# A change to a kernel

A Trainium2 kernel in raw Bass. Each change is traced through the code before it is run; then its result is given, and at the end why.

## The inputs

From the reference program:

~~~python
D_MODEL = 2048
BATCH = 1
SEQ = 256
DEPTH = 1
DA_HEADS = 4
DA_HD = 64
DA_W = DA_HEADS * 2 * DA_HD
SW_HEADS = 8
SW_KV = 2
SW_HD = 64
WINDOW = 128
SW_QW = SW_HEADS * SW_HD
SW_KW = SW_KV * SW_HD
MB_HEADS = 8
MB_HD = 64
MB_W = MB_HEADS * MB_HD
MB_BLOCK = 256
MB_TOPK = 3
MB_CHUNK = 32
Q_BLOCK = 128
N_BUCKETS = 32
MAX_DIST = 128
N_ATT_HEADS = DA_HEADS + SW_HEADS + MB_HEADS
N_BRANCH = 3
IN_W = 3 * DA_W + SW_QW + 2 * SW_KW + 3 * MB_W + N_BRANCH * D_MODEL
D_FF = 5632
CONV_W = 3
EPS = 1e-6
DEPTH_2 = 2
SB_HEADS = 8
SB_HEAD_DIM = 128
SB_WIDTH = SB_HEADS * SB_HEAD_DIM
POOL_WINDOWS = (2, 4, 8, 16)
POOL_GROUPS = len(POOL_WINDOWS)
POOL_WIDTH = D_MODEL - SB_WIDTH
POOL_GROUP_DIM = POOL_WIDTH // POOL_GROUPS
MIX_WIDTH = SB_WIDTH + POOL_WIDTH
EVEN_IN = 4 * SB_WIDTH + 2 * POOL_WIDTH
BLOCK_Q = 128
RWKV_HEAD_DIM = 64
RWKV_HEADS = D_MODEL // RWKV_HEAD_DIM
DECAY_LORA = 96
ICLR_LORA = 96
GN_EPS = 64e-5
L2_EPS = 1e-12
LN_EPS = 1e-5
N_EVEN = (DEPTH_2 + 1) // 2
def setup_inputs(seed=0):
    out = dict(first_inputs(seed))
    for name, value in second_inputs(seed + 1).items():
        if name != "x":
            out[name + "_2"] = value
    return out
def setup_inputs(seed=0):
    import zlib
    import numpy as np
    out = dict(_drawn_inputs(seed))
    spreads = {}
    factors = {'diff_subln_g': 3.129,
     'sinks': 5.254,
     'post_mix_g': 2.949,
     'pre_ffn_g': 3.091,
     'post_ffn_g': 4.315,
     'conv_b': 2.994,
     'od_w1_2': 8.0,
     'od_w2_2': 8.0,
     'od_a0_2': 7.562,
     'od_k_k_2': 23.03,
     'od_k_a_2': 4.981,
     'od_gn_w_2': 6.75,
     'od_gn_b_2': 25.304}
    for name, (base, spread) in spreads.items():
        noise = np.random.default_rng([zlib.crc32(name.encode()), seed]).standard_normal(out[name].shape)
        drawn = base * np.exp(spread * noise) if base else spread * noise
        out[name] = __import__('jax').numpy.asarray(drawn.astype(out[name].dtype))
    for name, factor in factors.items():
        out[name] = (out[name] * factor).astype(out[name].dtype)
    return out
~~~

## The kernel

This version passes the check below. Parts that the changes do not touch are left out, as marked.

~~~python
import math
from contextlib import ExitStack
import numpy as np
import concourse.bass as bass
from concourse import mybir
F32 = mybir.dt.float32
F32R = mybir.dt.float32r
ALU = mybir.AluOpType
ACT = mybir.ActivationFunctionType
AX = mybir.AxisListType
D = 2048
KT = D // 128
S = 256
# ... lines 14 to 20 left out
N_BUCKETS = 32
# ... lines 22 to 26 left out
def bucket_rows():
# ... lines 28 to 30 left out
    half = N_BUCKETS // 2
    nf = np.maximum(n, 1).astype(np.float32)
    large = half + (np.log(nf / np.float32(half)) / np.float32(math.log(MAX_DIST / half))
                    * np.float32(N_BUCKETS - half)).astype(np.int32)
    bucket = np.where(n < half, n, np.minimum(large, N_BUCKETS - 1))
# ... lines 36 to 41 left out
def constant_tables():
# ... lines 43 to 58 left out
    t["before"] = (r[:, None] < r[None, :]).astype(np.float32)
    q, m = r[:, None] % 64, r[None, :64]
    for k in range(6):
        a, b = q >> k, m >> k
        lower = (a == b + 1) & (b % 2 == 0)
        t[f"level{k}"] = (lower if k else (b == a + 1) & (a % 2 == 0)).astype(np.float32)
# ... lines 65 to 92 left out
def build(nc, a, segments="ABCD"):
# ... lines 94 to 141 left out
    def width_of(g):
        j, p, _ = chunk_of(g)
        return 0 if j is None else j.weights(p)[3]
# ... lines 145 to 153 left out
    def load_weights(sp):
        for j in jobs:
# ... lines 156 to 162 left out
            if not j.looped:
                for p in range(j.panels):
                    for c in range(j.chunks):
                        if j.name == "odd_out" and p == 0 and c == 2:
                            group_loads(sp)
                            await_step(sp, "prep_vec", "bonus_sum", GROUPS - 1)
                            await_step(sp, "prep_pe", "turn3", GROUPS - 1)
                        if j.name == "odd_out" and p == 1 and c == 0:
                            await_step(sp, "post_pool", "out", GROUPS - 3)
# ... lines 172 to 203 left out
    def split_units(eng, high, j, first, count, i=None):
        for m in range(first + AHEAD, first + AHEAD + count):
            n = 2 * j.g0 + m
            if i is None:
# ... lines 208 to 210 left out
                if high:
                    split_high(eng, n, n, w, 16 * (n // 8 + 1))
                else:
                    split_low(eng, n, n, w)
            else:
                per = j.looped * j.chunks
                last = j.g0 + (j.panels // j.looped - 1) * per + m // 2
                if not width_of(last):
                    raise ValueError("a looped job cannot end the stream")
                if high:
                    split_high(eng, i * (2 * per) + n, n, PANEL, i * (4 * per) + 16 * (n // 8 + 1))
                else:
                    split_low(eng, i * (2 * per) + n, n, PANEL)
    def splits(eng, high, j, g_rel, count, i=None):
        split_units(eng, high, j, 2 * g_rel, 2 * count, i)
    def split_early(eng, high):
        n = 2 * plan["odd_out"].g0 + AHEAD
        if high:
            split_high(eng, n, n, PANEL, 16 * (n // 8 + 1))
        else:
            split_low(eng, n, n, PANEL)
    def split_begin(eng, high, n):
        if high:
            split_high(eng, n, n, width_of(n // 2), 16)
        else:
            split_low(eng, n, n, width_of(n // 2))
    def panel_products(pe, j, p_static, g, P, ready=None, each=None):
# ... lines 238 to 241 left out
        for c in range(j.chunks):
            hi, lo, k0 = j.stationary(p_static, c)
            for half in range(2):
                n = (2 * (j.g0 + (p_static if isinstance(p_static, int) else p_static[1]) * j.chunks + c) + half) % 4
                pe.wait_ge(sem("w_low_made"), g * 2 + (2 * c + half + 1))
                for k in (2 * half, 2 * half + 1):
                    if ready is not None:
# ... lines 249 to 258 left out
            if each is not None:
                each(c)
    def evacuate(act, j, p_static, g_end, out, free=None, f=ACT.Copy, scale=None):
        width = j.weights(p_static)[3]
        par = (j.p0 + (p_static if isinstance(p_static, int) else p_static[1])) % 2
        if free is not None:
            free()
        act.wait_ge(sem("w_used"), g_end * 2)
        for t in range(2):
            if scale is None:
# ... lines 269 to 272 left out
    def run_pe(pe, j, ready_first=None, between=None, each=None):
        if not j.looped:
            for p in range(j.panels):
                r = ready_first if p == 0 else None
                panel_products(pe, j, p, j.g0 + p * j.chunks, j.p0 + p, r,
                               None if each is None else (lambda p: lambda c: each(p * j.chunks + c))(p))
# ... lines 279 to 281 left out
        if ready_first is not None:
# ... lines 283 to 287 left out
    def chunk_splits(eng, high, j, c, lead):
        if lead and c < 4:
            split_units(eng, high, j, 2 * c, 1)
            lead(c)
            split_units(eng, high, j, 2 * c + 1, 1)
        else:
            splits(eng, high, j, c, 1)
    def run_act(act, j, out, free=None, post=None, each=None, f=lambda p: ACT.Copy, scale=None, lead=None, begun=0):
        if not j.looped:
            for p in range(j.panels):
# ... lines 298 to 302 left out
                evacuate(act, j, p, j.g0 + (p + 1) * j.chunks, lambda t: out(p, t),
                         None if free is None else lambda: free(p), f(p), scale)
                if post:
                    post(p)
            return
        per = j.looped * j.chunks
        with act.Fori(0, j.panels // j.looped) as i:
            for q in range(j.looped):
                splits(act, True, j, q * j.chunks, j.chunks, i)
                evacuate(act, j, (i, q), i * per + (j.g0 + (q + 1) * j.chunks),
                         lambda t: out((i, q), t), None if free is None else lambda: free((i, q)), scale=scale)
                if post:
                    post((i, q))
    def run_vec(vec, j, post=None, each=None, lead=None, begun=0):
        if not j.looped:
            for p in range(j.panels):
# ... lines 319 to 323 left out
                if post:
                    post(p)
            return
        with vec.Fori(0, j.panels // j.looped) as i:
            for q in range(j.looped):
                splits(vec, False, j, q * j.chunks, j.chunks, i)
                if post:
                    post((i, q))
# ... lines 332 to 354 left out
    def turn_high(act, turn, out, scale=None, pairs=None):
        for n in pairs or range(turn.tiles // 2):
# ... lines 357 to 359 left out
            if scale is None or scale(2 * n) is None:
# ... lines 361 to 366 left out
    def turn_low(vec, turn, hi, lo, scale=None, pairs=None):
        for n in pairs or range(turn.tiles // 2):
# ... lines 369 to 371 left out
            if scale is None or scale(2 * n) is None:
# ... lines 373 to 383 left out
    def turned_ready(pe, turn):
        def ready(c, k):
            if c is None:
# ... lines 387 to 669 left out
    def a_act(act):
# ... lines 671 to 734 left out
        def gate(p):
# ... lines 736 to 738 left out
            act.activation(GA[:, :, col:col + PANEL], GA[:, :, col:col + PANEL], ACT.Sigmoid)
# ... lines 740 to 746 left out
        act.preload_act_table_set("sqrt_and_others")
        run_act_squares(act, plan["mix_out"], 16, JK, "mix")
        root_act(act, RT_mix)
    def a_vec(vec):
# ... lines 751 to 810 left out
        for i in range(NP + 3):
# ... lines 812 to 820 left out
            if 1 <= i <= NP:
                n = i - 1
                vec.wait_ge(sem("probs"), n + 1)
                sums = small[:, 64 + 4 * n:68 + 4 * n]
                vec.reciprocal(sums, sums).then_inc(sem("a_vec"), 1)
# ... lines 826 to 892 left out
        run_vec(vec, jb, mix, each=diff_turned)
# ... lines 894 to 898 left out
    def panel_squares(act, j, p, col, junk, name):
        par = (j.p0 + p) % 2
        last = p == j.panels - 1
        act.wait_ge(sem("w_used"), 2 * (j.g0 + (p + 1) * j.chunks))
        for t in range(2):
            if not last:
# ... lines 905 to 909 left out
            if last:
                op.then_inc(sem(name + "_squared"), 1)
        if not last:
            op.then_inc(sem("acc_free"), 1)
    def panel_gains(vec, j, p, y, row, name):
        par = (j.p0 + p) % 2
        last = p == j.panels - 1
        vec.wait_ge(sem("w_used"), 2 * (j.g0 + (p + 1) * j.chunks))
        for t in (1, 0) if last else (0, 1):
            if last and t == 0:
# ... lines 920 to 939 left out
    def run_vec_gains(vec, j, y, row, name, loaded, begun=0):
# ... lines 941 to 981 left out
    last = {"A": ("mix_added", 8), "B": ("ffn_added", 8), "C": ("even_normed", 8), "D": ("odd_normed", 4)}
# ... lines 983 to 1015 left out
        def turn_up(i, q, first=False):
# ... lines 1017 to 1044 left out
    def b_act(act):
# ... lines 1046 to 1116 left out
        act.preload_act_table_set("sqrt_and_others")
# ... lines 1118 to 1134 left out
        def panel(i, q, first=0, count=4):
# ... lines 1136 to 1216 left out
    before = at("c_before", [128, 128], F32, PH + 116)
# ... lines 1218 to 1238 left out
    def c_pool(gp):
# ... lines 1240 to 1249 left out
        gp.dma_start(before[:, :], table("before")).then_inc(sem("c_loaded"), 16)
# ... lines 1251 to 1260 left out
    def c_pe(pe):
# ... lines 1262 to 1332 left out
        def each(c):
# ... lines 1334 to 1336 left out
            for step, first in ((scores, STICK_AT), (logs, STICK_AT + 2), (values, STICK_AT + 4)):
                if head_at(c, first) is not None:
# ... lines 1339 to 1347 left out
    def c_act(act):
# ... lines 1349 to 1367 left out
        def each(c):
            if c % 4 == 0 and c // 4 in (1, 2, 5):
                act.preload_act_table_set("natural_log_exp_and_others")
            for step, first in ((softplus, STICK_AT + 1), (weights, STICK_AT + 3)):
                if head_at(c, first) is not None:
# ... lines 1373 to 1376 left out
        act.preload_act_table_set("sqrt_and_others")
        splits(act, True, plan["even_out"], 0, 16)
        norm_act(act, 0)
    def c_vec(vec):
# ... lines 1381 to 1398 left out
        mask = before[:, :].unsqueeze(1).to_broadcast([128, 2, 128])
# ... lines 1400 to 1431 left out
        def each(c):
# ... lines 1433 to 1435 left out
            for step, first in ((softplus, STICK_AT + 1), (gated_head, STICK_AT + 5)):
                if head_at(c, first) is not None:
# ... lines 1438 to 1474 left out
    GW = 256
    GROUPS = D // GW
# ... lines 1477 to 1488 left out
    TEMPS = [[at(f"d_t{8 * e + i}", [128, 2, GW], F32, (64, 16)[e] + 2 * i) for i in range(8)] for e in range(2)]
# ... lines 1490 to 1510 left out
    both = d_tables[:, 7 * 64:9 * 64]
# ... lines 1512 to 1514 left out
    OT = at("d_gated", [128, 2, D], F32, PH + 80)
    OH = [at(f"d_o_high{c}", [128, 4, S], F32R, PH + x) for c, x in enumerate((16, 42, 58, 0))]
    OL = [at(f"d_o_low{c}", [128, 4, S], F32R, PH + x) for c, x in enumerate((20, 46, 62, 4))]
    LE = at("d_even_rows", [128, 2, D], F32, PH + 96)
    LD = at("d_norm_rows", [128, 2, D], F32, PH + 80)
    x_kept2 = dram("x_kept2", [S, D])
    XKEPT2 = x_kept2.rearrange("(t p) d -> p t d", p=128)
    kept = dram("rkvg", [4, S, D])
    C = math.exp(-0.5)
    if "D" in segments:
        for n, (name, w) in enumerate((("r", "od_w_r_2"), ("k", "od_w_k_2"), ("v", "od_w_v_2"), ("g", "od_w_g_2"))):
            wv = kview(a[w][0])
            add_job("odd_" + name, (lambda wv: lambda p: (wv, 0, PANEL * p, PANEL))(wv), 4, 4,
                    (lambda n: lambda p, c: (dh[n % 2], dl[n % 2], 4 * c))(n), 0)
        w_oo = kview(a["od_w_o_2"][0])
        add_job("odd_out", lambda p: (w_oo, 0, PANEL * p, PANEL), 4, 4, lambda p, c: (OH[c], OL[c], 0), 0)
# ... lines 1531 to 1541 stand in the diff
        "level_act": [f"{k}T{t}" for k in range(1, 6) for t in range(2)],
        "first_vec": ["0T0", "0X0", "0T1", "0X1"],
        "level_vec": [
            x for k in range(1, 6) for x in (f"{k}Y0", f"{k}Y1", *((f"{k}X0", f"{k}X1") if k < 5 else ()))],
        "state_pe": ["r0", "w", "xq", "s", "p1", "p2", "o0", "ru"],
        "state_act": ["r0", "w", "xq", "o0"],
        "state_vec": ["u1", "g1", "rx13", "g2", "rx2", "u2", "u3", "o0", "o1"],
        "post_act": ["squares", "root"],
        "post_vec": ["sum", "mean", "centre", "var", "eps", "inverse", "norm"],
        "post_pool": ["bonus", "gain", "bias", "with_bonus", "out"],
    }
    def mark(section, step, n):
        return n * len(STEPS[section]) + (STEPS[section].index(step) + 1)
    def await_step(eng, section, step, n):
        eng.wait_ge(sem(section), mark(section, step, n))
    def by_head(x):
        return x[:, :, :].rearrange("p t (h e) -> p (t h) e", e=64)
# ... lines 1559 to 1563 left out
    def group_rows(sp, n):
# ... lines 1565 to 1570 left out
        if n >= 2:
            await_step(sp, "prep_pe", "lora", n - 2)
        for k, name in enumerate(("od_w2_2", "od_a2_2")):
            load(W2[n % 2][:, k, :], a[name][0][:, cols], "group")
        if n >= 2:
            await_step(sp, "prep_vec", "bonus_sum", n - 2)
# ... lines 1577 to 1580 left out
        if n >= 3:
            await_step(sp, "post_pool", "out", n - 3)
# ... lines 1583 to 1595 left out
    def group_loads(sp):
# ... lines 1597 to 1599 left out
        for n in range(GROUPS):
# ... lines 1601 to 1603 left out
    def loaded(eng, n):
        eng.wait_ge(sem(f"group_loaded{n % 3}"), 16 * 9 * (n // 3 + 1))
    def values_loaded(eng, n):
        eng.wait_ge(sem(f"values_loaded{n % 3}"), 16 * 4 * (n // 3 + 1))
    def prep_pe(pe, n, part):
        tk, tw, ta, tq, tr, te, tn, tb = TEMPS[min(n, 1)]
        par = n % 2
        if part == 1:
            loaded(pe, n)
            if n >= 1:
                await_step(pe, "score_vec", "11", n - 1)
            for i in range(2):
                for t in range(2):
                    mm = pe.matmul(PS[6 + i][:, GW * t:GW * t + GW], TH[:, i, 128 * t:128 * t + 128], W2[n % 2][:, i, :],
                                   start=True, stop=True)
            mm.then_inc(sem("prep_pe"), 1)
        if part == 2:
            await_step(pe, "prep_act", "sigmoids", n)
            for t in range(2):
                pe.matmul(PS[6][:, GW * t:GW * t + GW], centred[:, :], tw[:, t, :], start=True, stop=True)
            for p in range(2):
                for t in range(2):
# ... lines 1626 to 1637 stand in the diff
                for q, src in enumerate((AQ[par], tr, NEG_B[par], KH[par])):
                    tr_ = pe.transpose(PS[6 + j % 2][:, 128 * q:128 * q + 128], src[:, t, 128 * p:128 * p + 128],
                                       ident[:, :])
                tr_.then_inc(sem("prep_pe"), 1)
    def prep_act(act, n, part):
        tk, tw, ta, tq, tr, te, tn, tb = TEMPS[min(n, 1)]
# ... lines 1644 to 1671 stand in the diff
        tk, tw, ta, tq, tr, te, tn, tb = TEMPS[min(n, 1)]
        par = n % 2
        inc = lambda op: op.then_inc(sem("prep_pool"), 1)
        r, k, v, g = RKVG[n % 3]
# ... lines 1676 to 1691 stand in the diff
    def prep_vec(vec, n, part):
        tk, tw, ta, tq, tr, te, tn, tb = TEMPS[min(n, 1)]
        par = n % 2
        inc = lambda op: op.then_inc(sem("prep_vec"), 1)
        r, k, v, g = RKVG[n % 3]
        sq, inv = DSM[:, n % 3, 0:8], DSM[:, n % 3, 0:8]
        if part == 1:
            await_step(vec, "prep_pe", "lora", n)
            for i, dst in enumerate((tw, ta)):
                inc(vec.tensor_tensor(dst[:, :, :], PS[6 + i][:, :].rearrange("p (t n) -> p t n", t=2), row(n, W0 + i),
                                      ALU.add))
# ... lines 1703 to 1733 stand in the diff
        par = n % 2
        if part == 0:
            await_step(pe, "prep_act", "turned3", n)
        elif n >= 2:
            await_step(pe, "state_vec", "o1", n - 2)
        for p in range(2):
            for kind in range(2):
                for b in range(2):
                    for h in range(2):
                        f = FR[par][64 * h:64 * h + 64, 2 * part + p, :].rearrange("e (q s) -> e q s", q=4)
                        s = slice(64 * b, 64 * b + 64)
                        c = 256 * p + 128 * kind
                        mm = pe.matmul(PS[6 - 2 * part + h][s, c:c + 128], f[:, 2 + kind, s], f[:, 0:2, s],
                                       start=True, stop=True)
        mm.then_inc(sem("score_pe"), 1)
    def score_vec(vec, n, part):
        if n >= 2 and part == 0:
            await_step(vec, "state_pe", "o0", n - 2)
        await_step(vec, "score_pe", str(part), n)
        for h in range(2):
            vec.tensor_tensor(MBK[n % 2][:, :, part, h:4:2, :],
                              PS[6 - 2 * part + h][:, :].rearrange("x (p k m) -> x k p m", p=2, k=2),
                              both[:, :].unsqueeze(1).unsqueeze(1).to_broadcast([128, 2, 2, 128]), ALU.mult
                              ).then_inc(sem("score_vec"), 1)
# ... lines 1758 to 1761 left out
    def level_pe(pe, n, k, stage):
        if k == 0:
            return
        for t in range(2):
            x = T0[t] if k == 1 else XT[n % 2][t]
            if stage == "Y":
                await_step(pe, "level_vec" if k > 1 else "first_vec", f"{k - 1}X{t}", n)
                if k == 1 and n >= 1:
                    await_step(pe, "level_act", f"5T{t}", n - 1)
            else:
                await_step(pe, "level_vec", f"{k}Y{t}", n)
            for h in range(4):
                for b in range(2):
                    s = slice(64 * b, 64 * b + 64)
                    if stage == "Y":
# ... lines 1777 to 1780 left out
            op.then_inc(sem("level_pe"), 1)
    def level_act(act, n, k, stage):
        if stage == "T":
            for t in range(2):
                await_step(act, "level_pe", f"{k}T{t}", n)
                act.activation(XT[n % 2][t][:, :, :], level_bank(t), ACT.Copy).then_inc(sem("level_act"), 1)
    def level_vec(vec, n, k, stage):
        inc = lambda op: op.then_inc(sem("level_vec"), 1)
        flat = lambda x: x[:, :, :].rearrange("p h s -> p (h s)")
        for t in range(2):
            if k == 0:
                continue
            if stage == "Y":
                await_step(vec, "level_pe", f"{k}Y{t}", n)
# ... lines 1795 to 1797 left out
            elif k < 5:
                await_step(vec, "level_act", f"{k}T{t}", n)
                inc(vec.transpose(flat(XI[n % 2][t]), flat(XT[n % 2][t])))
    def first_level(vec, n, t):
        inc = lambda op: op.then_inc(sem("first_vec"), 1)
        flat = lambda x: x[:, :, :].rearrange("p h s -> p (h s)")
        await_step(vec, "score_vec", f"{t}1", n)
        if n >= 1:
            await_step(vec, "level_pe", f"1T{t}", n - 1)
# ... lines 1807 to 1823 left out
    def state_pe(pe, n, step):
# ... lines 1825 to 1827 left out
        inc = lambda op: op.then_inc(sem("state_pe"), 1)
# ... lines 1829 to 1836 left out
        if step == "r0":
            values_loaded(pe, n)
            if n >= 1:
                await_step(pe, "state_act", "xq", n - 1)
            every(2, lambda t, s, h: mk[t][s, h, 0:64], lambda t, s, h: v[s, t, 64 * h:64 * h + 64])
        if step == "w":
            await_step(pe, "level_act", "5T1", n)
            await_step(pe, "state_act", "r0", n)
            if n >= 1:
                await_step(pe, "state_act", "o0", n - 1)
            every(3, lambda t, s, h: x[t][s, h, :], lambda t, s, h: R0[s, t, 64 * h:64 * h + 64])
        if step == "xq":
            every(2, lambda t, s, h: x[t][s, h, :], lambda t, s, h: AQ[par][s, t, 64 * h:64 * h + 64])
        if step == "s":
            await_step(pe, "state_act", "xq", n)
            if n >= 1:
                await_step(pe, "state_vec", "o1", n - 1)
            if n + 1 < GROUPS:
                await_step(pe, "score_vec", "11", n + 1)
# ... lines 1856 to 1879 left out
        if step in ("p1", "p2"):
            c = int(step[1])
            await_step(pe, "state_vec", "rx13" if c == 1 else "u2", n)
# ... lines 1883 to 1890 left out
        if step == "o0":
# ... lines 1892 to 1905 left out
        if step == "ru":
            await_step(pe, "state_vec", "u3", n)
# ... lines 1908 to 1918 left out
    def state_act(act, n, step):
        for name, bank, out in (("r0", 2, R0), ("w", 3, WW), ("xq", 2, XQ), ("o0", 3, O0)):
            if step == name:
                await_step(act, "state_pe", name, n)
                act.activation(out[:, :, :], PS[bank][:, :].rearrange("p (t n) -> p t n", t=2), ACT.Copy
                               ).then_inc(sem("state_act"), 1)
    def state_vec(vec, n, step):
        par = n % 2
        inc = lambda op: op.then_inc(sem("state_vec"), 1)
# ... lines 1928 to 1941 left out
        if step == "s":
            await_step(vec, "state_pe", "s", n)
            fresh(0)
            passed(1)
            reads(1)
            passed(2)
            reads(0)
        if step == "p1":
            await_step(vec, "state_pe", "p1", n)
            fresh(1)
        if step == "p2":
            await_step(vec, "state_pe", "p2", n)
            fresh(2)
        if step == "ru":
            await_step(vec, "state_act", "o0", n)
            await_step(vec, "state_pe", "ru", n)
            if n >= 1:
                await_step(vec, "post_pool", "out", n - 1)
            for q in range(2):
                o = OO[:, :, :].rearrange("p t (k h e) -> p t k h e", k=2, h=2)[:, :, :, q, :]
# ... lines 1962 to 1990 stand in the diff
    def o_turn(pe, n):
        await_step(pe, "post_pool", "out", n)
        if n >= 2:
            pe.wait_ge(sem("turned_read"), TD_o.first + n - 1)
        for k in range(2):
            for t in range(2):
                f = 2 * n + k
                tr = pe.transpose(PS[6 + n % 2][:, 256 * k + 128 * t:256 * k + 128 * t + 128],
                                  OT[:, t, 128 * f:128 * f + 128], ident[:, :])
        tr.then_inc(sem("turned"), 1)
    def o_high(act, n):
        act.wait_ge(sem("turned"), TD_o.first + n + 1)
        act.activation(OH[n // 2][:, 2 * (n % 2):2 * (n % 2) + 2, :], PS[6 + n % 2][:, :], ACT.Copy
                       ).then_inc(sem("x_high_made"), 1)
    def o_low(vec, n):
        k = slice(2 * (n % 2), 2 * (n % 2) + 2)
        vec.wait_ge(sem("x_high_made"), TD_o.first_high + n + 1)
        vec.tensor_tensor(OL[n // 2][:, k, :], PS[6 + n % 2][:, :].rearrange("p (k s) -> p k s", k=2),
                          OH[n // 2][:, k, :].bitcast(F32), ALU.subtract).then_inc(sem("turned_read"), 1)
    def post_act(act, n, part):
        par = n % 2
        if part == 2:
            await_step(act, "post_vec", "centre", n)
            act.activation(P1[:, :, :], OO[:, :, :], ACT.Square).then_inc(sem("post_act"), 1)
        if part == 3:
            await_step(act, "post_vec", "eps", n)
            act.activation(DSM[:, n % 3, 32:40], DSM[:, n % 3, 32:40], ACT.Sqrt).then_inc(sem("post_act"), 1)
    def post_vec(vec, n, part):
        par = n % 2
        inc = lambda op: op.then_inc(sem("post_vec"), 1)
        m, w = DSM[:, n % 3, 24:32], DSM[:, n % 3, 32:40]
        if part == 1:
            await_step(vec, "state_vec", "o1", n)
            inc(vec.tensor_reduce(m, by_head(OO), AX.X, ALU.add))
            await_step(vec, "post_vec", "sum", n)
            inc(vec.tensor_scalar(m, m, 1.0 / 64, None, ALU.mult))
            await_step(vec, "post_vec", "mean", n)
            inc(vec.tensor_tensor(by_head(OO), by_head(OO), wide(m), ALU.subtract))
        if part == 2:
            await_step(vec, "post_act", "squares", n)
            inc(vec.tensor_reduce(w, by_head(P1), AX.X, ALU.add))
            await_step(vec, "post_vec", "var", n)
            inc(vec.tensor_scalar(w, w, 1.0 / 64, GN_EPS, ALU.mult, ALU.add))
        if part == 3:
            await_step(vec, "post_act", "root", n)
            inc(vec.reciprocal(w, w))
            await_step(vec, "post_vec", "inverse", n)
            inc(vec.tensor_tensor(by_head(OO), by_head(OO), wide(w), ALU.mult))
    def post_pool(gp, n, part):
        par = n % 2
        inc = lambda op: op.then_inc(sem("post_pool"), 1)
# ... lines 2042 to 2044 left out
        if part == 4:
            await_step(gp, "post_vec", "norm", n)
            inc(gp.tensor_tensor(OO[:, :, :], OO[:, :, :], row(n, GNW), ALU.mult))
            await_step(gp, "post_pool", "gain", n)
            inc(gp.tensor_tensor(OO[:, :, :], OO[:, :, :], row(n, GNB), ALU.add))
            await_step(gp, "post_pool", "bias", n)
            inc(gp.tensor_tensor(OO[:, :, :], OO[:, :, :], P2[:, :, :], ALU.add))
            await_step(gp, "post_pool", "with_bonus", n)
# ... lines 2053 to 2061 left out
    def d_pool(gp):
        d_ready(gp)
        gp.dma_start(XKEPT2, X[:, :, :]).then_inc(sem("x_kept2"), 16)
        for i, name in enumerate(("od_w1_2", "od_a1_2")):
            gp.dma_start(LW[i][:, :, :], a[name][0].rearrange("(k p) n -> p k n", p=128)).then_inc(sem("lora_loaded"), 16)
        def store(k, p):
            gp.wait_ge(sem("acc_free"), plan["odd_" + GEMMS[k]].p0 + p + 3)
            gp.dma_start(kept[k].rearrange("(t p) d -> p t d", p=128)[:, :, PANEL * p:PANEL * p + PANEL],
                         DS[p % 2][:, :, :]).then_inc(sem(f"rkvg_stored{p % 2}"), 16)
        for k in range(3):
            for p in range(4):
                store(k, p)
        first = tables["level0"][0]
        gp.wait_ge(sem("w_used"), 2 * plan["odd_g"].g0)
        gp.dma_start(d_tables[:, :], a["tables"][:, first:first + D_TABLES]).then_inc(sem("d_loaded"), 16)
        gp.wait_ge(sem("d_loaded"), 16)
        for t in range(2):
            op = gp.tensor_copy(T0[t], bcast4(ident_b))
# ... lines 2080 to 2087 stand in the diff
            n = 4 * (rows.stop - rows.start)
            if n == 8:
                gp.wait_ge(sem("w_used"), 2 * plan["odd_out"].g0)
            gp.tensor_copy(STEPS_I[:, rows, :, :].rearrange("p a h s -> p (a h) s"),
                           ident_b.unsqueeze(1).to_broadcast([128, n, 64])).then_inc(sem("identities_made"), 1)
        for par in range(2):
            gp.wait_ge(sem(f"rkvg_stored{par}"), 16 * 8)
        gp.wait_ge(sem("w_low_made"), 2 * (plan["odd_out"].g0 + 2))
        await_step(gp, "prep_pe", "turn3", 0)
        await_step(gp, "prep_vec", "bonus_sum", 0)
        gp.memset(UU[:, 0, :, :], 0.0)
        gp.memset(RX[:, 0, :, :], 0.0).then_inc(sem("state_cleared"), 1)
        def rows_back(rows, layer, what):
            for i, nm in enumerate(("ln_g_2", "ln_b_2")):
                gp.dma_start(rows[:, i, :], a[nm][layer].partition_broadcast(128)).then_inc(sem(what), 16)
        def last(gp, half):
            if half == 3:
                await_step(gp, "state_pe", "xq", GROUPS - 1)
                rows_back(LE, 0, "even_rows_loaded")
            if half == 6:
# ... lines 2108 to 2114 stand in the diff
        def turn_more(c):
            turn_pe(pe, TD_x, lambda k, t: X[:, t, 128 * k:128 * k + 128],
                    lambda n: pe.wait_ge(sem("even_normed"), 2 * (n // 2) + 2), pairs_of(c))
        def lora(i):
            pe.wait_ge(sem("lora_loaded"), 32)
            pe.wait_ge(sem("mixed"), (9, 12)[i])
            m = MT["wa"[i]]
            for k in range(KT):
                mm = pe.matmul(PS[4 + i][0:LORA, 0:S], LW[i][:, k, :], m[:, k, :], start=(k == 0), stop=(k == KT - 1))
            mm.then_inc(sem("lora_products"), 1)
        def mix_ready(n, c, k):
            if k == 0:
                pe.wait_ge(sem("mix_low_made"), 4 * n + c + 1)
            if n == 0 and k == 2 and c < 2:
                turn_more(c + 2)
        def first_group(c):
# ... lines 2131 to 2137 stand in the diff
        turn_more(1)
        for n, name in enumerate(GEMMS):
            run_pe(pe, plan["odd_" + name], (lambda n: lambda c, k: mix_ready(n, c, k))(n), None,
                   (lambda c: lora((c - 8) // 2) if c in (8, 10) else None) if n == 0 else first_group if n == 3 else None)
# ... lines 2142 to 2148 stand in the diff
        def high(n, i):
            k = slice(4 * i, 4 * i + 4)
            if n == 1:
                act.wait_ge(sem("lora_products"), 2)
            act.wait_ge(sem("mixed"), 4 * (0, 3, 4, 5)[n] + i + 1)
            act.activation(dh[n % 2][:, k, :], MT[GEMMS[n]][:, k, :], ACT.Copy).then_inc(sem("mix_high_made"), 1)
        def turned_rows(i):
            for n in pairs_of(i):
                m = TD_x.first + n
                act.wait_ge(sem("turned"), m + 1)
                for k in range(2):
                    f = 2 * n + k
                    op = act.activation(xT[:, f, :], PS[4 + m % 4][:, 256 * k:256 * k + 256], ACT.Identity,
                                        scale=lncols[:, f:f + 1], bias=lncols[:, 16 + f:17 + f])
                op.then_inc(sem("turned_read"), 1)
        turned_rows(0)
        turned_rows(1)
        high(0, 0)
        stores = [0]
        def free(p):
            if stores[0] >= 2:
                act.wait_ge(sem(f"rkvg_stored{p % 2}"), 16 * (stores[0] // 2))
            stores[0] += 1
        def lora(i):
            act.wait_ge(sem("lora_products"), i + 1)
            act.activation(TH[:, i, :], PS[4 + i][0:LORA, 0:S], ACT.Tanh if i == 0 else ACT.Copy
                           ).then_inc(sem("lora_hidden"), 1)
        for n, name in enumerate(GEMMS):
            def post(p, n=n):
                if n == 0 and p == 2:
                    lora(0)
                    lora(1)
            def each(c, n=n):
                first = 12 if n == 0 else 5
                if n < 3 and first <= c < first + 4:
                    high(n + 1, c - first)
# ... lines 2185 to 2191 stand in the diff
        split_early(act, True)
        jo = plan["odd_out"]
        def last(act, half):
            if half == 1:
                act.preload_act_table_set("sqrt_and_others")
            for n in EARLY.get(half, ()):
# ... lines 2198 to 2204 stand in the diff
        norm_act(act, 1)
        act.wait_ge(sem("norm_shift_made"), 1)
        for n in range(4):
            cols = slice(PANEL * n, PANEL * n + PANEL)
            for t in range(2):
                op = act.activation(X[:, t, cols], X[:, t, cols], ACT.Identity, scale=small[:, 52 + t:53 + t],
                                    bias=small[:, 54 + t:55 + t])
            op.then_inc(sem("centred"), 1)
    def d_vec(vec):
        def shift(i):
            k = slice(4 * i, 4 * i + 4)
            vec.wait_ge(sem("turned_read"), TD_x.first + 2 * i + 2)
            vec.tensor_tensor(xx[:, k, 1:S], xT[:, k, 0:S - 1], xT[:, k, 1:S], ALU.subtract)
            vec.tensor_scalar(xx[:, k, 0:1], xT[:, k, 0:1], -1.0, None, ALU.mult).then_inc(sem("shift_made"), 1)
        def mixed(name, i):
            if name in "kv":
                vec.wait_ge(sem("lora_products"), "kv".index(name) + 1)
# ... lines 2222 to 2237 left out
        FIRST = {4: "w0", 5: "w1", 6: "w2 a0", 7: "w3 a1", 8: "a2", 9: "a3", 10: "k0", 11: "k1", 12: "k2", 13: "k3"}
# ... lines 2239 to 2243 left out
        for n, name in enumerate(GEMMS):
            def lead(c):
                if c < 3:
                    mixed_first(c + 1)
            def each(c, n=n):
                if n == 0:
                    if c < 3:
                        low(0, c + 1)
                    for what in FIRST.get(c, "").split():
                        mixed(what[0], int(what[1]))
                    if c >= 14:
                        low(1, 2 * c - 28)
                        low(1, 2 * c - 27)
                    if c == 0:
                        normed_piece(vec, 3)
                elif n < 3 and c < 4:
                    mixed(GEMMS[n + 1], c)
                elif n < 3 and 5 <= c < 9:
# ... lines 2262 to 2268 stand in the diff
        split_early(vec, False)
        jo = plan["odd_out"]
        def last(vec, half):
            for n in EARLY.get(half, ()):
# ... lines 2273 to 2279 stand in the diff
            cols = slice(PANEL * p, PANEL * p + PANEL)
            split_units(vec, False, jo, max(8 * p, 4), 8 * p + 6 - max(8 * p, 4))
            if p == 0:
                vec.wait_ge(sem("x_back2"), 16)
                vec.wait_ge(sem("even_rows_loaded"), 32)
            vec.tensor_tensor(X[:, :, cols], X[:, :, cols], LE[:, 0, cols].unsqueeze(1).to_broadcast([128, 2, PANEL]),
                              ALU.mult).then_inc(sem("x_gained"), 1)
            splits(vec, False, jo, 4 * p + 3, 1)
            vec.wait_ge(sem("x_gained"), 2 * p + 1)
            vec.tensor_tensor(X[:, :, cols], X[:, :, cols], LE[:, 1, cols].unsqueeze(1).to_broadcast([128, 2, PANEL]),
                              ALU.add).then_inc(sem("x_gained"), 1)
            vec.wait_ge(sem("x_gained"), 2 * p + 2)
            panel_middles(vec, jo, p, "odd", 1)
        norm_scales(vec, 1)
        vec.scalar_tensor_tensor(out=small[:, 54:56], in0=small[:, 48:52:2], scalar=-1.0, in1=small[:, 52:54],
                                 op0=ALU.mult, op1=ALU.mult).then_inc(sem("norm_shift_made"), 1)
        vec.wait_ge(sem("d_norm_loaded"), 32)
# ... lines 2297 to 2356 left out
~~~

## The check

Each version is built for the chip and then run in the instruction-level simulator with its race detector on. The run must end, and the outputs must be finite and agree with the reference within bounds. A version can fail by a data race, a semaphore race, a deadlock, NaN or inf, wrong values, a read of memory that it has not written, or a refusal by the build. The simulator fills memory that was never written with NaN and refuses most reads of bytes that still belong to an earlier tile. The race detector takes semaphore waits and drains, with what follows from them, as order. Queue order serves between TensorE's matmuls and transposes, except in the row-tile case below; on another engine it does not order a compute instruction's write after an earlier compute instruction's read, whatever the distance. It also counts as data races, when nothing orders them, two engines on one PSUM bank and 32-partition quadrant, reads included; two matmuls from different row tiles of one tiling mode into one bank and quadrant; and two Pool instructions in which different Q7 cores both read or both write the same 16 partitions, the cores being counted from each operand's start partition. A wait on an engine's compute instruction covers its earlier compute instructions. Most reads of SBUF or PSUM bytes last written under another tensor's name are refused, padding included.

## Change 1, to the kernel above

~~~diff
--- before.py
+++ after.py
@@ -1531,11 +1531,11 @@
         TD_x, TD_o = Turn(16, False), Turn(16, True)
     STEPS = {
         "prep_pe": ["lora", "sums", "turn0", "turn1", "turn2", "turn3"],
-        "prep_act": ["sigmoids", "squares", "root", "growth", "state_decay", "before", "turned0", "turned1", "turned2",
+        "prep_act": ["squares", "sigmoids", "root", "growth", "state_decay", "before", "turned0", "turned1", "turned2",
                      "turned3"],
         "prep_pool": ["kk", "r", "k", "rk", "rkr"],
-        "prep_vec": ["lora_w", "lora_a", "norm_sum", "norm_floor", "norm_inverse", "kk", "a1", "k_new", "cs_before",
-                     "u", "b", "a", "bonus_sum"],
+        "prep_vec": ["lora_w", "lora_a", "norm_sum", "norm_floor", "norm_inverse", "kk", "a1", "k_new", "u",
+                     "cs_before", "b", "a", "bonus_sum"],
         "score_pe": ["0", "1"],
         "score_vec": ["00", "01", "10", "11"],
         "level_pe": [f"{k}{s}{t}" for k in range(1, 6) for s in "YT" for t in range(2)],
@@ -1626,12 +1626,12 @@
                     mm = pe.matmul(PS[7][:, 3 * p:3 * p + 3], tw[:, t, 128 * p:128 * p + 128], spans[:, 3 * t:3 * t + 3],
                                    start=(t == 0), stop=(t == 1))
             mm.then_inc(sem("prep_pe"), 1)
-        if part in (5, 6):
-            if part == 5:
+        if part in (6, 7):
+            if part == 6:
                 await_step(pe, "prep_vec", "a", n)
                 await_step(pe, "prep_pool", "k", n)
                 await_step(pe, "prep_act", "state_decay", n)
-            for j in (0, 1) if part == 5 else (2, 3):
+            for j in (0, 1) if part == 6 else (2, 3):
                 if j >= 2:
                     await_step(pe, "prep_act", f"turned{j - 2}", n)
                 t, p = j // 2, j % 2
@@ -1644,28 +1644,32 @@
         par = n % 2
         inc = lambda op: op.then_inc(sem("prep_act"), 1)
         if part == 1:
-            await_step(act, "prep_vec", "lora_a", n)
-            act.activation(tw[:, :, :], tw[:, :, :], ACT.Sigmoid)
-            inc(act.activation(ta[:, :, :], ta[:, :, :], ACT.Sigmoid))
             await_step(act, "prep_pool", "kk", n)
             if n >= 1:
                 await_step(act, "prep_pe", "turn3", n - 1)
             inc(act.activation(tq[:, :, :], tk[:, :, :], ACT.Square))
+            act.preload_act_table_set("sigmoid_and_others")
         if part == 2:
+            await_step(act, "prep_vec", "lora_a", n)
+            act.activation(tw[:, :, :], tw[:, :, :], ACT.Sigmoid)
+            inc(act.activation(ta[:, :, :], ta[:, :, :], ACT.Sigmoid))
+        if part == 3:
             await_step(act, "prep_vec", "norm_sum", n)
             inc(act.activation(DSM[:, n % 3, 0:8], DSM[:, n % 3, 0:8], ACT.Sqrt))
-        if part == 3:
+        if part == 4:
+            act.preload_act_table_set("exp_and_others")
             await_step(act, "prep_pe", "sums", n)
             cs = PS[6][:, :].rearrange("p (t n) -> p t n", t=2)
             act.activation(tr[:, :, :], cs, ACT.Exp, scale=-C)
             inc(act.activation(te[:, :, :], cs, ACT.Exp, scale=C))
             inc(act.activation(DSM[:, n % 3, 8:14], PS[7][:, 0:6], ACT.Exp, scale=-C))
+        if part == 5:
             await_step(act, "prep_vec", "cs_before", n)
             inc(act.activation(tq[:, :, :], tq[:, :, :], ACT.Exp, scale=-C))
-        if part in (5, 6):
-            if part == 5 and n >= 2:
+        if part in (6, 7):
+            if part == 6 and n >= 2:
                 await_step(act, "state_vec", "rx2", n - 2)
-            for j in (0, 1) if part == 5 else (2, 3):
+            for j in (0, 1) if part == 6 else (2, 3):
                 await_step(act, "prep_pe", f"turn{j}", n)
                 inc(act.activation(FR[par][:, j, :], PS[6 + j % 2][:, :], ACT.Copy))
     def prep_pool(gp, n, part):
@@ -1676,16 +1680,18 @@
         if part == 1:
             loaded(gp, n)
             if n >= 1:
-                await_step(gp, "prep_vec", "bonus_sum", n - 1)
+                await_step(gp, "prep_vec", "a", n - 1)
             inc(gp.tensor_tensor(tk[:, :, :], k[:, :, :], row(n, KK), ALU.mult))
-        if part == 3:
+        if part == 4:
             await_step(gp, "prep_act", "growth", n)
             inc(gp.tensor_tensor(tr[:, :, :], r[:, :, :], tr[:, :, :], ALU.mult))
             await_step(gp, "prep_vec", "k_new", n)
             if n >= 2:
                 await_step(gp, "state_pe", "s", n - 2)
             inc(gp.tensor_tensor(KH[par][:, :, :], tn[:, :, :], te[:, :, :], ALU.mult))
-        if part == 4:
+        if part == 5:
+            if n >= 1:
+                await_step(gp, "prep_vec", "bonus_sum", n - 1)
             inc(gp.tensor_tensor(tb[:, :, :], r[:, :, :], tn[:, :, :], ALU.mult))
             await_step(gp, "prep_pool", "rk", n)
             inc(gp.tensor_tensor(tb[:, :, :], tb[:, :, :], row(n, RK), ALU.mult))
@@ -1703,31 +1709,32 @@
         if part == 2:
             await_step(vec, "prep_act", "squares", n)
             inc(vec.tensor_reduce(sq, by_head(tq), AX.X, ALU.add))
+        if part == 3:
             await_step(vec, "prep_act", "root", n)
             inc(vec.tensor_scalar(inv, sq, 1e-12, None, ALU.max))
             await_step(vec, "prep_vec", "norm_floor", n)
             inc(vec.reciprocal(inv, inv))
             await_step(vec, "prep_vec", "norm_inverse", n)
             inc(vec.tensor_tensor(by_head(tk), by_head(tk), wide(inv), ALU.mult))
-        if part == 3:
             inc(vec.scalar_tensor_tensor(out=tn[:, :, :], in0=ta[:, :, :], scalar=-1.0, in1=row(n, KA), op0=ALU.add,
                                          op1=ALU.mult))
             await_step(vec, "prep_vec", "a1", n)
             inc(vec.scalar_tensor_tensor(out=tn[:, :, :], in0=tn[:, :, :], scalar=1.0, in1=k[:, :, :], op0=ALU.add,
                                          op1=ALU.mult))
+            inc(vec.scalar_tensor_tensor(out=ta[:, :, :], in0=ta[:, :, :], scalar=-1.0, in1=tk[:, :, :],
+                                         op0=ALU.mult, op1=ALU.mult))
+        if part == 4:
             await_step(vec, "prep_act", "growth", n)
             inc(vec.tensor_tensor(tq[:, :, :], PS[6][:, :].rearrange("p (t n) -> p t n", t=2), tw[:, :, :],
                                   ALU.subtract))
-            inc(vec.scalar_tensor_tensor(out=ta[:, :, :], in0=ta[:, :, :], scalar=-1.0, in1=tk[:, :, :],
-                                         op0=ALU.mult, op1=ALU.mult))
+        if part == 5:
             if n >= 2:
                 await_step(vec, "state_pe", "s", n - 2)
             await_step(vec, "prep_vec", "u", n)
             inc(vec.tensor_tensor(NEG_B[par][:, :, :], ta[:, :, :], te[:, :, :], ALU.mult))
-        if part == 4:
             await_step(vec, "prep_act", "before", n)
             inc(vec.tensor_tensor(AQ[par][:, :, :], tk[:, :, :], tq[:, :, :], ALU.mult))
-        if part == 7:
+        if part == 8:
             await_step(vec, "prep_pool", "rkr", n)
             inc(vec.tensor_reduce(DSM[:, n % 3, 16:24], by_head(tb), AX.X, ALU.add))
     def score_pe(pe, n, part):
@@ -1962,29 +1969,43 @@
                 first = O0[:, :, :].rearrange("p t (k h e) -> p t k h e", k=2, h=2)[:, :, :, q, :]
                 inc(vec.tensor_tensor(o, first, PS[4 + q][:, 0:256].rearrange("p (t k e) -> p t k e", t=2, k=2),
                                       ALU.add))
-    STATE_AT = {1: ["r0"], 2: ["w", "xq"], 3: ["s"], 4: ["p1"], 5: ["p2", "o0"], 6: ["ru"]}
-    PREP_AT = {1: 1, 3: 2, 4: 3, 5: 4, 6: 5, 7: 6, 10: 7}
+    STATE_AT = {2: ["w", "xq"], 3: ["s"], 4: ["p1"], 5: ["p2", "o0"], 6: ["ru"]}
     POST_AT = {6: 1, 7: 2, 8: 3, 9: 4}
     SCORE_AT = {8: 0, 9: 1}
-    def pipeline(eng, level, state, prep, post, score, first, last):
+    PE_AHEAD, PE_BEHIND = {3: [2]}, {1: [1], 6: [6], 7: [7]}
+    ACT_AHEAD, ACT_BEHIND = {1: [1], 2: [2]}, {3: [3, 4], 4: [5], 6: [6], 7: [7]}
+    VEC_AHEAD, VEC_BEHIND = {3: [3, 4]}, {1: [1], 2: [2], 4: [5], 10: [8]}
+    POOL_AHEAD, POOL_BEHIND = {}, {4: [4], 5: [5]}
+    def pipeline(eng, level, state, prep, post, score, first, last, ahead, behind):
         for part in range(2):
             first(eng, 0, part)
         for n in range(GROUPS + 1):
             for half in range(1, 11):
-                if n < GROUPS:
+                if n < GROUPS and not (level is level_vec and half == 9):
                     level(eng, n, (half + 1) // 2, "TY"[half % 2])
+                if n + 1 < GROUPS:
+                    for part in ahead.get(half, ()):
+                        prep(eng, n + 1, part)
                 if n >= 1 and half in STATE_AT:
                     for step in STATE_AT[half]:
                         state(eng, n - 1, step)
-                if n + 1 < GROUPS and half in PREP_AT:
-                    prep(eng, n + 1, PREP_AT[half])
+                if n + 1 < GROUPS:
+                    for part in behind.get(half, ()):
+                        prep(eng, n + 1, part)
+                if prep is prep_pool and (half == 8 and n + 2 < GROUPS):
+                    prep(eng, n + 2, 1)
                 if n >= 1 and half in POST_AT:
                     post(eng, n - 1, POST_AT[half])
+                if n < GROUPS and level is level_vec and half == 8:
+                    level(eng, n, 5, "Y")
                 if n + 1 < GROUPS and half in SCORE_AT:
                     score(eng, n + 1, SCORE_AT[half])
                     first(eng, n + 1, SCORE_AT[half])
+                if n < GROUPS and half == R0_AT:
+                    state(eng, n, "r0")
                 if n == GROUPS:
                     last(eng, half)
+    R0_AT = 9
     def idle(*args):
         pass
     EARLY = {1: (0, 1), 2: (2, 3), 3: (4,), 4: (5,), 5: (6,)}
@@ -2080,8 +2101,8 @@
         op.then_inc(sem("identities_made"), 1)
         prep_pool(gp, 0, 1)
         store(3, 0)
-        prep_pool(gp, 0, 3)
         prep_pool(gp, 0, 4)
+        prep_pool(gp, 0, 5)
         for p in range(1, 4):
             store(3, p)
         for rows in (slice(0, 2), slice(2, 10)):
@@ -2108,7 +2129,8 @@
                 await_step(gp, "state_vec", "o1", GROUPS - 1)
                 gp.wait_ge(sem("x_kept2"), 16)
                 gp.dma_start(X[:, :, :], XKEPT2).then_inc(sem("x_back2"), 16)
-        pipeline(gp, idle, idle, prep_pool, post_pool, idle, idle, last)
+        prep_pool(gp, 1, 1)
+        pipeline(gp, idle, idle, prep_pool, post_pool, idle, idle, last, POOL_AHEAD, POOL_BEHIND)
         gp.wait_ge(sem("turned"), TD_o.first + 8)
         rows_back(LD, 1, "d_norm_loaded")
     def d_pe(pe):
@@ -2131,7 +2153,7 @@
             if c in (1, 4, 7, 8):
                 if c == 4:
                     pe.wait_ge(sem("d_loaded"), 16)
-                prep_pe(pe, 0, {1: 1, 4: 2, 7: 5, 8: 6}[c])
+                prep_pe(pe, 0, {1: 1, 4: 2, 7: 6, 8: 7}[c])
             if c in (9, 10):
                 score_pe(pe, 0, c - 9)
         turn_more(0)
@@ -2142,7 +2164,7 @@
         def last(pe, half):
             for n in EARLY.get(half, ()):
                 o_turn(pe, n)
-        pipeline(pe, level_pe, state_pe, prep_pe, idle, score_pe, idle, last)
+        pipeline(pe, level_pe, state_pe, prep_pe, idle, score_pe, idle, last, PE_AHEAD, PE_BEHIND)
         await_step(pe, "state_act", "o0", GROUPS - 1)
         run_pe(pe, plan["odd_out"], turned_ready(pe, TD_o), None, lambda c: o_turn(pe, 7) if c == 2 else None)
     def d_act(act):
@@ -2185,7 +2207,8 @@
                 if n == 0 and c < 3:
                     high(0, c + 1)
                 if n == 3 and c in (3, 4, 5, 8, 9):
-                    prep_act(act, 0, {3: 1, 4: 2, 5: 3, 8: 5, 9: 6}[c])
+                    for part in {3: (1, 2), 4: (3,), 5: (4, 5), 8: (6,), 9: (7,)}[c]:
+                        prep_act(act, 0, part)
             run_act(act, plan["odd_" + name], lambda p, t: DS[p % 2][:, t, :], free, post, each,
                     lead=(lambda c: turned_rows(c + 2) if c < 2 else None) if n == 0 else None, f=
                     lambda p, name=name: ACT.Silu if name == "g" else ACT.Copy)
@@ -2198,7 +2221,7 @@
                 o_high(act, n)
             if half in (7, 8):
                 split_units(act, True, jo, half - 6, 1)
-        pipeline(act, level_act, state_act, prep_act, post_act, idle, idle, last)
+        pipeline(act, level_act, state_act, prep_act, post_act, idle, idle, last, ACT_AHEAD, ACT_BEHIND)
         split_units(act, True, jo, 3, 1)
         o_high(act, 7)
         split_units(act, True, jo, 4, 28)
@@ -2262,7 +2285,8 @@
                     low(n + 1, c - 5)
                 elif n == 3:
                     if c in (2, 4, 5, 6, 12):
-                        prep_vec(vec, 0, {2: 1, 4: 2, 5: 3, 6: 4, 12: 7}[c])
+                        for part in {2: (1,), 4: (2, 3), 5: (4,), 6: (5,), 12: (8,)}[c]:
+                            prep_vec(vec, 0, part)
                     if c in (10, 11):
                         score_vec(vec, 0, c - 10)
             run_vec(vec, plan["odd_" + name], None, each, lead if n == 0 else None)
@@ -2273,7 +2297,8 @@
                 o_low(vec, n)
             if half in (7, 8):
                 split_units(vec, False, jo, half - 6, 1)
-        pipeline(vec, level_vec, state_vec, prep_vec, post_vec, score_vec, first_level, last)
+        pipeline(vec, level_vec, state_vec, prep_vec, post_vec, score_vec, first_level, last, VEC_AHEAD,
+                 VEC_BEHIND)
         split_units(vec, False, jo, 3, 1)
         o_low(vec, 7)
         for p in range(4):
~~~

### Trace

1. The diff in order.
   - STEPS: `prep_act` swaps `squares` and `sigmoids`; `prep_vec` puts `u` before `cs_before`.
   - `prep_pe`: parts 5, 6 become 6, 7 (PS[6], PS[7]).
   - `prep_act`: squares is part 1 and sigmoids part 2; root, growth and before become parts 3, 4, 5; two table preloads are added.
   - `prep_pool`: kk waits for `a` of n-1, and the `bonus_sum` wait moves to the write of tb.
   - `prep_vec`: the chain floor..u joins in part 3, cs_before is alone in part 4, and b and a are in part 5.
   - `pipeline`: ahead and behind tables; kk runs two groups on at half 8; vec level 5Y moves to half 8; r0 moves to half 9 of its own group.
   - The group 0 calls in pool, PE, act and vec are renumbered, and `prep_pool(gp, 1, 1)` is added before the pool pipeline.

2. Do emissions still match the marks?
   - Act emits squares(1), sigmoids(2), root(3), growth(4), state_decay(5), before(6), turned0..3(7..10). Halves 1, 2, 3, 3, 4, 6, 7 keep that order.
   - Vec emits lora_w, lora_a, norm_sum, floor, inverse, kk, a1, k_new, u(9), cs_before(10), b(11), a(12), bonus_sum(13) over halves 1, 2, 3, 3, 4, 10.
   - State: r0 of n comes after ru of n-1 (half 6) and before w of n (half 2 of the next trip). `state_pe` and `state_act` keep their order. For n=7, r0 runs in trip 7 under `n < GROUPS`. The counts agree.

3. Does the moved u read tk before kk has landed? The Trainium skill says VectorE's DRAIN does not make a same-engine read-after-write safe. Between them stands `await_step(vec, "prep_vec", "a1", n)`, and a1 follows kk, so that wait covers kk's write. The same wait orders a1's read of ta before u overwrites it. Vec has also waited for `root`, which follows sigmoids on act, so ta is final. cs_before writes tq after root, and root waited for norm_sum, the reader of tq. Act's exp waits for `cs_before`, mark 10. The hazards close.

4. Is any temp overwritten early now that kk waits only for `a`?
   - tk: for n-1 its readers are squares, u and a. Act's squares precedes norm_sum, so `a` covers all three.
   - tq: act squares of n waits for kk, hence for a of n-1, the last reader.
   - te: its readers are b (before a) and pool k of n-1 (earlier than kk of n on Pool). Act also waits for turn3 of n-1, which required k and a.
   - tr: turn3 covers the transposes, and Pool rk does not read tr.
   - tn: Pool rk of n-1 reads it. Vec bonus_sum of n-1 waited for `rkr` in the previous trip, before a1 of n.
   - tb: the moved wait for bonus_sum of n-1 stands right before `tb = r * tn`.
   - ta, tw: lora of n waits for `score_vec` 11 of n-1, later on vec than b and cs_before, and PE's own sums precedes it.
   
   None is left open.

5. Can kk of n+2 at half 8 hang Pool? It waits for `loaded(gp, n + 2)`. Sync's `group_rows(n+2)` waits for `lora` n and `bonus_sum` n, both emitted by trip n-1. It then has `if n >= 3: await_step(sp, "post_pool", "out", n - 3)`, which is out of n-1, emitted on Pool at half 9, after this wait. If a "group" load stood after that line, Pool would deadlock in trip 1. The group count is 9 and the values count 4. The prep code waits only for `loaded` and reads W2 twice, r, k and the rows W0, W0+1, KK, KA, RK: exactly 9. What remains is v, g, GNW, GNB: exactly 4, the data that the state and post steps consume. So the gated tail fits the values loads. Lines 1583 to 1595 are left out, so this closes by count and not by sight. Earlier in Sync's queue, values of n+1 need out of n-2, emitted in trip n-1.

6. Cross-engine order in a middle trip, n=3, preparing group 4.
   - PE half 1 gives lora; vec half 1 gives lora_a; act half 1 does squares (kk of 4 came in trip 2) and half 2 sigmoids; PE half 3 ahead gives sums.
   - Vec half 2 gives norm_sum; act half 3 gives root, then growth after sums. Vec half 3 ahead takes both before `state s`, and neither needs that state. PE's s waits for xq of 2 and score 11 of 3, both already issued.
   - Act half 4 needs cs_before from vec half 3; vec half 4 needs `before` for a; Pool half 4 needs growth and k_new; PE half 6 needs all of them.
   
   Each wait points at something reachable.

7. Vec 5Y at half 8 waits for PE 5Y, issued at half 9. PE first issues score 0 of n+1, needing turned3 (act half 7). PE 5Y then needs 4X of n, which vec issued at the start of half 8. PE score 1 needs o1 of n-1 from vec half 6. Vec reaches score_vec 0 afterwards. No cycle forms. Buffers of part 0 swap order with 5Y; part 1 already ran after 5Y.

8. Is r0 early? It reads MBK of n: PE's level 1Y waited for first_vec 0X0 and 0X1, which follow score_vec. It reads v behind `values_loaded(pe, n)`, gated by out of n-3. It writes bank 2: it waits for `xq` of n-1, and PE's 5Y wait for 4X1 covers vec's state reads through half 6. For n=0 the GEMM evacuations on act precede 4T, which 4X followed. Act's write to R0 follows every earlier PE state product. MBK of n is rewritten only after state_pe o0 of n. In the r0-to-w stretch, w waits for `state_act` r0.

9. Group 0: act c=3 does parts 1, 2; vec c=4 does 2, 3 and act c=4 root; PE c=4 sums needs sigmoids from act c=3; act c=5 does 4, 5 against vec c=5 part 4 and c=6 part 5. Nothing circular. Pool kk of 1 was already preceded by a wait for bonus_sum of 0. The preloads name sets that the Trainium skill lists; Sqrt still gets a load.

10. PSUM: sums overwrites PS[6], PS[7] after sigmoids, hence after lora_a. Act's growth and vec's cs_before share bank 6, ordered by `growth`. The turns wait for `a` and `state_decay`. No collision appears.

11. Weighing: no fault follows from the printed lines. The riskiest new access is Pool's kk of n+2, closed for data by `await_step(gp, "prep_vec", "a", n - 1)` and for progress by the 9 and 4 split of the loads. The remaining doubt is the hidden load order or a hidden alias of tk. The forecast is that the version passes.

Verdict before the run: it passes the check (chance of passing: 82 in 100).

### Result

The version passed the check. It also gave the right result on a Trainium2 chip.

## Why change 1 passed

A near version failed with a data race:

~~~text
PsumBankConflict: PSUM bank conflict (core 0): DVE READ(bank6) and the earlier Activation READ(bank6) both use PSUM bank 6, partitions 0-31, and nothing orders them: the earlier instruction is Activation instruction #1242 and engine DVE is only synchronized with Activation instructions through #1240.
Prior Instruction I-15102 : ACT Activation out=[dt.float32@d_t5_198_set:[[512, 128], [1, 512]]] in=[dt.float32@bank6_set:[[512, 128], [1, 512]], 0, 0.6065306597126334, 0] func=ActivationFunctionType.Exp  update:S[prep_act]++1
[cut]
~~~

From that version to this one:

~~~diff
--- before.py
+++ after.py
@@ -1725,11 +1725,11 @@
                                          op0=ALU.mult, op1=ALU.mult))
         if part == 4:
-            await_step(vec, "prep_pe", "sums", n)
+            await_step(vec, "prep_act", "growth", n)
             inc(vec.tensor_tensor(tq[:, :, :], PS[6][:, :].rearrange("p (t n) -> p t n", t=2), tw[:, :, :],
                                   ALU.subtract))
         if part == 5:
-            await_step(vec, "prep_act", "growth", n)
             if n >= 2:
                 await_step(vec, "state_pe", "s", n - 2)
+            await_step(vec, "prep_vec", "u", n)
             inc(vec.tensor_tensor(NEG_B[par][:, :, :], ta[:, :, :], te[:, :, :], ALU.mult))
             await_step(vec, "prep_act", "before", n)
~~~

The place that could break most easily is PSUM bank 6 after `sums`. Act reads it twice (`tr` with `scale=-C`, `te` with `scale=C`), and vec reads it once for `cs_before`. Both read what the same PE step wrote. The Trainium skill counts two engines reading one bank and quadrant at once as a collision, and the check does too.

What keeps them apart is `await_step(vec, "prep_act", "growth", n)` before the `tq` subtraction. `growth` is the increment on the `te` Exp, and a wait on an engine's compute instruction covers its earlier compute instructions, so both reads are done.

The near version waited there only for `sums` and took `growth` later, before `b`. Its message names an Activation Exp with scale 0.6065306597126334, which is `C`, reading bank6 into `d_t5`. Index 5 of `TEMPS[0]` is `te` of group 0, so this is the `growth` instruction, #1242. The DVE read of bank6 that the message pairs with it is likely `cs_before`. DVE was ordered only through #1240, an earlier Activation instruction that the message does not name.

In the passing version the earlier `growth` wait also covers `te` for `b`, and `await_step(vec, "prep_vec", "u", n)` orders `b` after `u` wrote `ta`. The near version lacks that second wait at `b`; its message says nothing of it.

The trace in hindsight. Step 10 decided it: "Act's growth and vec's cs_before share bank 6, ordered by `growth`". It spent one line there, and step 11 named Pool's `kk` as the riskiest access instead.

One false count, in step 4: "for n-1 its readers are squares, u and a". Vec's `kk` step also reads `tk`, in place. It precedes `a`, so the wait still covers it. The trace never checked `b`'s read of the `ta` that `u` wrote; the `u` wait closes it.

Step 5 rested on the left-out lines 1583 to 1595, with the place of the `out` wait, between the 9 group loads and the 4 values loads, inferred from the printed counts. Step 8 rested on left-out `state_pe` lines. The pass settles, for the simulator, that neither hides a deadlock or race. The separate chip run gave the right result.

To carry over. When a PSUM reader is moved or split into its own part, check that it is ordered against the other engine's reads of that bank, one way or the other, and not just after the matmul that filled it, since two unordered reads of one bank and quadrant also collide.
